# A change to a kernel

A Trainium2 kernel in raw Bass. Each change is traced through the code before it is run; then its result is given, and at the end why.

## The inputs

From the reference program:

~~~python
D_MODEL = 1024
BATCH = 1
SEQ = 1024
DEPTH = 1
CHUNK = 64
D_MIX = D_MODEL
ATTN_WIDTH = D_MIX // 2
HGRN_WIDTH = D_MIX - ATTN_WIDTH
ATTN_HEAD_DIM = 64
ATTN_HEADS = ATTN_WIDTH // ATTN_HEAD_DIM
HGRN_HEAD_DIM = 128
HGRN_HEADS = HGRN_WIDTH // HGRN_HEAD_DIM
LEFT_CHUNKS = 8
BAND = (LEFT_CHUNKS + 1) * CHUNK
REL_CLIP = 128
N_REL = 2 * REL_CLIP + 1
D_FF = 2816
RMS_EPS = 1e-6
PROJ_SIZES = (ATTN_WIDTH, ATTN_WIDTH, ATTN_WIDTH, HGRN_WIDTH, HGRN_WIDTH, HGRN_WIDTH, HGRN_WIDTH)
PROJ_COLS = sum(PROJ_SIZES)
PROJ_SPLITS = tuple(int(v) for v in np.cumsum(PROJ_SIZES)[:-1])
kernel_name = "hybrid_chunk_attn_hgrn2_macaron"
_drawn_inputs = setup_inputs
def setup_inputs(seed: int = 0) -> dict:
    key = jax.random.key(seed)
    ks = jax.random.split(key, 20)
    f32 = jnp.float32
    def w(k, shape, fan_in):
        return jax.random.normal(k, shape, f32) * (fan_in ** -0.5)
    def gain(k, shape):
        return 1.0 + 0.05 * jax.random.normal(k, shape, f32)
    return {
        "x": jax.random.normal(ks[0], (BATCH, SEQ, D_MODEL), f32),
        "ffn1_norm_g": gain(ks[1], (DEPTH, D_MODEL)),
        "ffn1_w_gate": w(ks[2], (DEPTH, D_MODEL, D_FF), D_MODEL),
        "ffn1_w_up": w(ks[3], (DEPTH, D_MODEL, D_FF), D_MODEL),
        "ffn1_w_down": w(ks[4], (DEPTH, D_FF, D_MODEL), D_FF),
        "mix_norm_g": gain(ks[5], (DEPTH, D_MODEL)),
        "w_in": w(ks[6], (DEPTH, D_MODEL, PROJ_COLS), D_MODEL),
        "attn_q_norm_g": gain(ks[7], (DEPTH, ATTN_HEAD_DIM)),
        "attn_k_norm_g": gain(ks[8], (DEPTH, ATTN_HEAD_DIM)),
        "attn_rel_bias": 0.1 * jax.random.normal(ks[9], (DEPTH, ATTN_HEADS, N_REL), f32),
        "hgrn_lower_bounds": 0.1 * jax.random.normal(ks[10], (DEPTH + 1, HGRN_WIDTH), f32),
        "hgrn_out_norm_g": gain(ks[11], (DEPTH, HGRN_HEAD_DIM)),
        "w_out": w(ks[12], (DEPTH, D_MIX, D_MODEL), D_MIX),
        "ffn2_norm_g": gain(ks[13], (DEPTH, D_MODEL)),
        "ffn2_w_gate": w(ks[14], (DEPTH, D_MODEL, D_FF), D_MODEL),
        "ffn2_w_up": w(ks[15], (DEPTH, D_MODEL, D_FF), D_MODEL),
        "ffn2_w_down": w(ks[16], (DEPTH, D_FF, D_MODEL), D_FF),
    }
def setup_inputs(seed=0):
    import zlib
    import numpy as np
    out = dict(_drawn_inputs(seed))
    spreads = {}
    factors = {'attn_q_norm_g': 8.0,
     'attn_k_norm_g': 8.0,
     'attn_rel_bias': 8.0,
     'hgrn_lower_bounds': 8.0,
     'hgrn_out_norm_g': 2.704,
     'ffn2_norm_g': 2.968}
    for name, (base, spread) in spreads.items():
        noise = np.random.default_rng([zlib.crc32(name.encode()), seed]).standard_normal(out[name].shape)
        drawn = base * np.exp(spread * noise) if base else spread * noise
        out[name] = __import__('jax').numpy.asarray(drawn.astype(out[name].dtype))
    for name, factor in factors.items():
        out[name] = (out[name] * factor).astype(out[name].dtype)
    return out
~~~

## The kernel

This version passes the check below. Parts that the changes do not touch are left out, as marked.

~~~python
from contextlib import ExitStack
import numpy as np
import concourse.bass as bass
from concourse import mybir
F32 = mybir.dt.float32
F32R = mybir.dt.float32r
U8 = mybir.dt.uint8
ALU = mybir.AluOpType
ACT = mybir.ActivationFunctionType
AX_X = mybir.AxisListType.X
P = 128
T = 1024
D = 1024
TT = T // P
KT = D // P
HALF = 512
# ... lines 17 to 19 left out
AH = 8
DH = 64
PROJ_OUTS = 8 * 7
HH = 4
CHUNK = 64
KEY_TILES = 5
BAND = KEY_TILES * P
# ... lines 27 to 30 left out
MASKED = -1.0e30
# ... lines 32 to 81 left out
UNITS = [[(7, 5, 0)], [(6, 5, 0)], [(5, 5, 0)], [(4, 5, 0)],
         [(3, 4, 0), (0, 1, 4 * P)], [(2, 3, 0), (1, 2, 3 * P)]]
NU = 2 * len(UNITS)
PAIRS = AH // 2
NV = NU * PAIRS
# ... lines 87 to 89 left out
OUT_STEPS = NU // 2
STEPS = NV // 2
CAT_ORDER = (4, 5, 6, 7, 0, 1, 2, 3)
def out_step(p, g):
    return OUT_STEPS * (p + 1) + (0 if g == 0 else 1 if p == PAIRS - 1 else 2)
def unit(v):
    return v // NU, v % 2, UNITS[(v % NU) // 2]
# ... lines 97 to 113 left out
def build(nc, x, ffn1_norm_g, ffn1_w_gate, ffn1_w_up, ffn1_w_down, mix_norm_g, w_in, attn_q_norm_g,
# ... lines 115 to 117 left out
    with ExitStack() as ctx:
        feat = nc.dram_tensor("feat_scratch", [2 * HH * P, T], F32, kind="Internal").ap()
        tok = nc.dram_tensor("tok_scratch", [T, 5, HALF], F32, kind="Internal").ap()
        ro_d = nc.dram_tensor("ro_scratch", [T, HALF], F32, kind="Internal").ap()
        bias_d = nc.dram_tensor("bias_scratch", [AH, P, BAND], F32, kind="Internal").ap()
        ext_d = nc.dram_tensor("ext_scratch", [AH, EXT], F32, kind="Internal").ap()
        hid_d = nc.dram_tensor("hid_scratch", [NPROD, NPAIR, P, HALF], F32, kind="Internal").ap()
        wd_d = nc.dram_tensor("wd_scratch", [4, NPAIR, P, HALF], F32, kind="Internal").ap()
        x_d = nc.dram_tensor("x_scratch", [T, D], F32, kind="Internal").ap()
        def keep(name, shape, dt=F32, where=ctx, side="left"):
            return where.enter_context(nc.sbuf_tensor(name, shape, dt, side=side))
        def sem(name):
            return ctx.enter_context(nc.semaphore(name))
        ident = keep("ident", [P, P])
# ... lines 132 to 137 stand in the diff
        qkg = keep("qkg", [P, 2])
        ssq = keep("ssq", [P, 2, 16])
        rsq = keep("rsq", [P, 2, 16])
        raw = keep("raw", [P, RING, 1024])
        whi = keep("whi", [P, RING, 1024], F32R)
# ... lines 143 to 158 left out
        with ExitStack() as c:
            hThi = keep("hThi", [P, KT, T], F32R, c)
            hTlo = keep("hTlo", [P, KT, T], F32R, c)
# ... lines 162 to 170 left out
        with ExitStack() as c:
            vin = keep("v_in", [P, 2, TT, P], where=c)
            qT = keep("qT", [P, 2, T], where=c)
            kT = keep("kT", [P, 2, T], where=c)
            bias = keep("bias", [P, 2, 2, BAND], where=c)
            S = keep("S", [P, SLOTS, BAND], where=c)
            Pr = keep("Pr", [P, SLOTS, BAND], where=c)
            PT = keep("PT", [P, SLOTS, BAND], where=c)
            used = 4 * (4 * T + 2 * TT * P + 4 * BAND + 3 * SLOTS * BAND)
            keep("clear_of_hT_and_y", [P, (4 * 2 * KT * T + 4 * 2 * D - used) // 4], where=c)
# ... lines 181 to 183 left out
            outT = keep("outT", [P, 2, T], where=c)
        with ExitStack() as c:
            fF = keep("fF", [P, T], where=c, side="right")
            fQ = keep("fQ", [P, T], where=c, side="right")
            hK = keep("hK", [P, T], where=c, side="right")
            hQ = keep("hQ", [P, T], where=c, side="right")
            hV = keep("hV", [P, TT, P], where=c, side="right")
            hG = keep("hG", [P, TT, P], where=c, side="right")
            tot = keep("tot", [P, T], where=c, side="right")
            aT = keep("aT", [P, T], where=c, side="right")
            kS = keep("kS", [P, TT, P], where=c, side="right")
            st = keep("st", [P, TT, P], where=c, side="right")
            mk = keep("mk", [P, (LEVELS - 1) * HALF], U8, c, "right")
            sso = keep("sso", [P, TT], where=c, side="right")
            rso = keep("rso", [P, TT], where=c, side="right")
        with ExitStack() as c:
            cat = keep("cat", [P, TT, D], where=c, side="right")
        qin = y[:, 1, :].rearrange("p (t c) -> p t c", t=TT)
        kin = gain[:, :].rearrange("p (t c) -> p t c", t=TT)
        relrow = aT[0:AH, 0:N_REL]
        extrow = kS[0:AH, :, :].rearrange("p a b -> p (a b)")[:, 0:EXT]
        def y_slot(R, t):
            return y[:, t % 2, :] if R == R_MIX else xs[:, t, :]
        def weight(buf, w, F):
            at = (w + 2 * F) % PLACES
            return buf[:, at // 2, at % 2 * HALF:(at % 2 + 1) * HALF]
        def raw_weight(w):
            e, i = WEIGHTS[w]
# ... lines 212 to 224 left out
        ps = ctx.enter_context(nc.psum_tensor("ps", [P, 8 * HALF], F32))
        def bank(b, n=HALF):
            return ps[:, b * HALF:b * HALF + n]
# ... lines 228 to 241 left out
        y_ready = sem("y_ready")
        turned = sem("turned")
# ... lines 244 to 279 left out
        proj_done = sem("proj_done")
        proj_evac = sem("proj_evac")
        proj_stored = [sem(f"proj_stored{s}") for s in range(2)]
# ... lines 283 to 308 left out
        rel_loaded = sem("rel_loaded")
        ext_step = sem("ext_step")
        ext_stored = sem("ext_stored")
        bias_stored = sem("bias_stored")
        qk_gain_loaded = sem("qk_gain_loaded")
        qk_gain_ready = sem("qk_gain_ready")
# ... lines 315 to 321 stand in the diff
        qk_rstd = sem("qk_rstd")
        qk_normed = sem("qk_normed")
        qk_turned = sem("qk_turned")
        qkT_ready = sem("qkT_ready")
        unit_scores = sem("unit_scores")
# ... lines 327 to 331 left out
        unit_out = sem("unit_out")
# ... lines 333 to 337 left out
        pool_passed = sem("pool_passed")
        block = ctx.enter_context(nc.Block())
        def wait_PT(eng, v):
            if by_scalar(v):
                eng.wait_ge(PT_by_scalar, (v + 1) // 3)
# ... lines 343 to 349 stand in the diff
        def _(sp):
            def piece(m, adv, src, shape):
                if m >= RING:
                    sp.wait_ge(split_lo, m - RING + 1 + adv)
                else:
                    sp.wait_ge(piece_ready, NPIECE - 3 + m if m < 3 else NPIECE - 4)
# ... lines 356 to 358 left out
                sp.dma_start(dst, src).then_inc(raw_loaded[slot(m)], 16)
            def gate_up(F, e, w_gate, w_up):
                if e >= 2:
                    sp.wait_ge(w_ready, NW * F + (weight_no(e - 2, S4) if e > 2 else weight_no(0, 3)) + 1)
                elif F:
                    sp.wait_ge(split_lo, P_OUT + PIECES_OUT)
# ... lines 365 to 367 left out
                for r, w in enumerate((wg, wu)):
                    dst = raw[:, 2 * (e % 2) + r, :].rearrange("p (k c) -> p k c", k=KT)
                    sp.dma_start(dst, w[:, :, f * P:(f + 1) * P]).then_inc(gu_loaded[e % 2], 16)
            def load_down(F, k, w_down):
                if k:
                    sp.wait_ge(wd_stored, 64 * (NPAIR * F + k))
                else:
                    sp.wait_ge(t34_ready, 4 * F + 4)
                for half in range(2):
                    f = k + NPAIR * half
                    dst = wdb[:, 2 * half:2 * half + 2, :].rearrange("p a c -> p (a c)")
                    sp.dma_start(dst, w_down[0][f * P:(f + 1) * P, :]).then_inc(wd_loaded, 16)
            def store_down_sums(F, k):
                sp.wait_ge(wd_sums, 4 * (NPAIR * F + k) + 4)
                for a in range(4):
                    sp.dma_start(wd_d[a, k], wdb[:, a, :]).then_inc(wd_stored, 16)
            def store_hid(F, e, i):
                sp.wait_ge(hid_ready, 2 * FT * F + 2 * e + (2 if i == A22 else 1))
                sp.dma_start(hid_d[i, e // 2], hid[:, e % 2, 1 if i == A22 else 0, :])\
                  .then_inc(hid_stored[i], 16)
            def store_hid_sum(F, k, i):
                at = {S3: 1, S1: 2, S2: 3, S4: 4}[i]
                sp.wait_ge(hid_sums, 4 * (NPAIR * F + k) + at)
                src = {S3: hidS[:, :], S1: hid[:, 0, 1, :], S2: hid[:, 0, 0, :], S4: hid[:, 1, 0, :]}[i]
                sp.dma_start(hid_d[i, k], src).then_inc(hid_stored[i], 16)
            def down_piece(F, n, w_down):
                i, k = n // NPAIR, n % NPAIR
                if n >= RAW_RING:
                    sp.wait_ge(piece_ready, NPIECE * F + n - RAW_RING + 1)
                elif n < 2:
                    sp.wait_ge(w_ready, NW * F + weight_no(FT - 2, S4) + 1)
                elif n < 4:
                    sp.wait_ge(w_ready, NW * (F + 1))
                else:
                    sp.wait_ge(prod_done, SEQ * (F + 1))
                if k == 0:
                    sp.wait_ge(hid_stored[i], 16 * NPAIR * (F + 1))
                    if i == 1:
                        sp.wait_ge(wd_stored, 64 * NPAIR * (F + 1))
                dst = raw_piece(n)
                here = piece_loaded[n % RAW_RING]
                sp.dma_start(dst[:, 0:HALF], hid_d[i, k]).then_inc(here, 16)
# ... lines 410 to 414 left out
                sp.dma_start(dst[:, HALF:D], src).then_inc(here, 16)
            def ffn(F, w_gate, w_up, w_down, x_src):
# ... lines 417 to 438 left out
                for n in range(8, NPIECE):
                    down_piece(F, n, w_down)
                    if n >= 12 and n % 2 == 0 and (n - 12) // 2 < TT:
                        t = (n - 12) // 2
                        if t == 0:
                            for i in range(NPROD):
                                sp.wait_ge(hid_stored[i], 16 * NPAIR * (F + 1))
                        sp.dma_start(xs[:, t, :], x_src[t * P:(t + 1) * P, :]).then_inc(x_loaded[t], 16)
                    if F and n == 46:
                        for tt in range(4):
                            sp.wait_ge(taken, EVACS + 8 + tt + 1)
                            sp.dma_start(out[0, tt * P:(tt + 1) * P, 0:HALF], xs[:, tt, 0:HALF])\
                              .then_inc(out_stored, 16)
            for t in range(4):
                sp.dma_start(xs[:, t, :], x[0, t * P:(t + 1) * P, :]).then_inc(x_loaded[t], 16)
            gate_up(0, 0, ffn1_w_gate, ffn1_w_up)
            for t in range(4, TT):
                sp.dma_start(xs[:, t, :], x[0, t * P:(t + 1) * P, :]).then_inc(x_loaded[t], 16)
# ... lines 457 to 460 left out
                for q in range(4):
                    piece(n0 + q, adv, wi[q][:, :, ds(col, HALF)], 2)
            mix_group(3 * HALF, P_MIX, 0)
            with sp.Fori(0, 3) as n:
                mix_group(HALF * n + 4 * HALF, P_MIX + 4, 4 * n)
# ... lines 466 to 474 stand in the diff
                sp.wait_ge(x_added, TT + t + 1)
                sp.dma_start(x_d[t * P:(t + 1) * P, :], xs[:, t, :]).then_inc(x_saved[t], 16)
            ffn(1, ffn2_w_gate, ffn2_w_up, ffn2_w_down, x_d)
            for t in range(4, TT):
                sp.wait_ge(taken, EVACS + 20 + t - 4 + 1)
                sp.dma_start(out[0, t * P:(t + 1) * P, :], xs[:, t, :]).then_inc(out_stored, 16)
            for t in range(4):
                sp.wait_ge(taken, EVACS + 24 + t + 1)
                sp.dma_start(out[0, t * P:(t + 1) * P, HALF:D], xs[:, t, HALF:D]).then_inc(out_stored, 16)
            sp.wait_ge(out_stored, 16 * 12)
        @block.tensor
        def _(pe):
# ... lines 487 to 491 left out
            def turn_tile(R, t):
                r = TT * R + t
                if R == R_CAT:
                    if t == 0:
                        pe.wait_ge(head_out, 2 * PAIRS - 1)
# ... lines 497 to 501 left out
                else:
                    pe.wait_ge(y_ready, TT * norm_no(R) + t + 1)
# ... lines 504 to 519 left out
                for k in range(KT):
                    mm = pe.transpose(ps[:, c0 + k * P:c0 + (k + 1) * P],
                                      src[:, k * P:(k + 1) * P], ident[:, :])
                mm.then_inc(turned, 1)
# ... lines 524 to 601 left out
            def group(n0, advn, feature, hook):
                base = P_MIX + 4 * n0
                for o in range(8):
                    idx = 8 * n0 + o
                    if idx >= 4:
                        pe.wait_ge(proj_evac, idx - 3 + 8 * advn)
# ... lines 608 to 626 left out
                    mm.then_inc(proj_done, 1)
                    hook(2 * o + 1)
            def hgrn(j):
                def hook(at):
                    if at in LEVEL_AT:
                        L = LEVEL_AT[at]
                        pe.wait_ge(scaled, 9 * j + L + 1)
                        if L == 0:
                            pe.wait_ge(ro_ready, j + 1)
                            for c in range(TT):
                                mm = pe.matmul(ps[:, c * P:(c + 1) * P], hK[:, c * P:(c + 1) * P],
                                               fQ[:, c * P:(c + 1) * P], start=True, stop=True)
                        else:
# ... lines 640 to 644 left out
                            for c in range(TT):
                                mm = pe.matmul(
                                    ps[:, b * HALF + c * 64:b * HALF + (c + 1) * 64],
                                    hK[:, c * P:(c + 1) * P], q[:, c, :, 1, :], start=True, stop=True)
                        mm.then_inc(scores_done, 1)
                    elif at == TURN_AT:
                        pe.wait_ge(scaled, 9 * j + 9)
                        for c in range(TT):
                            mm = pe.transpose(ps[:, c * P:(c + 1) * P], hK[:, c * P:(c + 1) * P], ident[:, :])
                        mm.then_inc(k_turned, 1)
                    elif at == OUTER_AT:
# ... lines 656 to 658 left out
                        for c in range(TT - 1):
                            mm = pe.matmul(ps[:, 2 * HALF + c * P:2 * HALF + (c + 1) * P],
                                           kS[:, c, :], hV[:, c, :], start=True, stop=True)
                        mm.then_inc(outer_done, 1)
                    elif at == READ_AT:
                        pe.wait_ge(state_step, 7 * j + 7)
                        for c in range(TT):
                            dst = ps[:, c * P:(c + 1) * P]
# ... lines 667 to 683 left out
            with pe.Fori(0, HH - 1) as j:
                group(3, j, False, hgrn(j))
            def turn_qk(p, w, b):
                pe.wait_ge(qk_normed, 2 * p + w + 1)
                for t in range(TT):
                    mm = pe.transpose(ps[:, b * HALF + t * P:b * HALF + (t + 1) * P],
                                      (qin, kin)[w][:, t, :], ident[:, :])
                mm.then_inc(qk_turned, 2)
            last_head = hgrn(HH - 1)
            def last_hook(at):
                last_head(at)
                if at == OUTER_AT:
                    pe.wait_ge(proj_evac, 54)
                    turn_qk(0, 0, 4)
                if at == READ_AT:
                    turn_qk(0, 1, 2)
            group(3 + HH - 1, 0, False, last_hook)
            def scores(w):
                p, _, parts = unit(2 * w)
# ... lines 703 to 708 stand in the diff
                last = [None, None]
                for t, n, c0 in parts:
                    lo = (t - n + 1) * P
                    for c, m in ((c0, min(n * P, HALF - c0)), (HALF, c0 + n * P - HALF)):
# ... lines 713 to 719 stand in the diff
                last[0].then_inc(unit_scores, 1)
                last[1].then_inc(unit_scores, 1)
            def turn(v):
                pe.wait_ge(unit_exp, v + 1)
                if v:
                    wait_PT(pe, v - 1)
                else:
                    pe.wait_ge(qkT_ready, 2)
                for c in range(KEY_TILES):
                    mm = pe.transpose(ps[:, 4 * HALF + c * P:4 * HALF + (c + 1) * P],
                                      Pr[:, v % SLOTS, c * P:(c + 1) * P], ident[:, :])
                mm.then_inc(unit_turned, 1)
            def values(w):
                p, _, parts = unit(2 * w)
                wait_PT(pe, 2 * w)
                wait_PT(pe, 2 * w + 1)
                if 2 * w % NU == 0:
# ... lines 737 to 744 stand in the diff
                        for hd in range(2):
                            rows = slice(hd * DH, (hd + 1) * DH)
                            mm = pe.matmul(ps[rows, b:b + P], vin[:, p % 2, t - n + 1 + c, rows],
                                           PT[:, (2 * w + hd) % SLOTS, c0 + c * P:c0 + (c + 1) * P],
                                           start=(c == 0), stop=(c == n - 1))
                mm.then_inc(unit_out, 2)
            def wait_half_bank(what, p, n):
                if what == "qk":
                    if n:
                        pe.wait_ge(qkT_ready, 4 * p + n)
                    elif p > 1:
                        pe.wait_ge(head_out, 2 * (p - 2) + 2)
                elif n == 0:
                    if p < PAIRS - 1:
                        pe.wait_ge(qkT_ready, 4 * p + 8)
# ... lines 760 to 763 left out
            def turn_half(p, n):
                pe.wait_ge(qk_normed, 2 * p + n // 2 + 1)
                wait_half_bank("qk", p, n)
                for t in range(4):
                    mm = pe.transpose(ps[:, 7 * HALF + t * P:7 * HALF + (t + 1) * P],
                                      (qin, kin)[n // 2][:, 4 * (n % 2) + t, :], ident[:, :])
                mm.then_inc(qk_turned, 1)
            def turn_out(p, g):
                pe.wait_ge(outT_ready, NU * p + (NU - 4 if g == 0 else NU))
                wait_half_bank("out", p, g)
                for t in range(4):
                    c0 = (4 * (1 - g) + t) * P
                    b = 7 * HALF
                    mm = pe.transpose(ps[:, b + t * P:b + (t + 1) * P],
                                      outT[:, p % 2, c0:c0 + P], ident[:, :])
                mm.then_inc(out_turned, 1)
            def halves(w, place):
                p, step = w // OUT_STEPS, w % OUT_STEPS
                if place == 0:
                    for g in range(2):
                        for q in range(PAIRS - 1 if g else PAIRS):
                            if out_step(q, g) == w:
                                turn_out(q, g)
                if p + 1 < PAIRS:
# ... lines 788 to 803 left out
            turn_out(PAIRS - 1, 1)
            for h in range(2):
                for t in range(TT):
# ... lines 807 to 809 left out
                    if h == 0 and t == 1:
                        pe.wait_ge(head_out, 2 * PAIRS)
# ... lines 812 to 834 left out
        def _(act):
            def split(m, adv=0):
# ... lines 837 to 840 left out
                act.activation(whi[:, s, :], raw[:, s, :], ACT.Copy).then_inc(split_hi, 1)
            def square(R, t):
# ... lines 843 to 852 left out
                if R == R_FFN2 and t == 0:
                    act.wait_ge(qk_ss, 2 * PAIRS)
                act.activation(junk[:, :], xs[:, row, :], ACT.Square,
                               accum_out=ss[:, q:q + 1]).then_inc(ss_ready, 1)
            def hT_hi(R, t):
                r = TT * R + t
                act.wait_ge(turned, r + 1)
                c0 = turn_bank(R, t) * HALF
                if R == R_CAT:
                    if t == 0:
                        act.wait_ge(unit_out, NV)
# ... lines 864 to 866 left out
                src = ps[:, c0:c0 + D].rearrange("p (k c) -> p k c", k=KT)
                act.activation(hThi[:, :, t * P:(t + 1) * P], src, ACT.Copy).then_inc(hT_hi_ready, 1)
            def keep_turned(R, t):
                F = R // R_FFN2
                c0 = turn_bank(R, t) * HALF
                act.wait_ge(turned, TT * R + t + 1)
                act.activation(xs[:, t, :], ps[:, c0:c0 + D], ACT.Copy).then_inc(z_copied, 1)
# ... lines 874 to 876 left out
                act.activation(hThi[:, k0:KT, t * P:(t + 1) * P], src, ACT.Copy).then_inc(hT_hi_ready, 1)
            def t1_hi(F, j):
                act.wait_ge(t1_made, 4 * F + j + 1)
                act.activation(hThi[:, 0:4, HALF + j * P:HALF + (j + 1) * P],
                               xs[:, 4 + j, 0:HALF].rearrange("p (k c) -> p k c", k=4), ACT.Copy)\
                   .then_inc(t1_hi_ready, 1)
            def t2_hi(F, j):
                act.wait_ge(t2_made, 4 * F + j + 1)
                act.activation(hXhi[:, 8:12, j * P:(j + 1) * P],
                               xs[:, 4 + j, HALF:D].rearrange("p (k c) -> p k c", k=4), ACT.Copy)\
                   .then_inc(t2_hi_ready, 1)
            def t34_hi(F, j):
                act.wait_ge(t34_made, 4 * F + j + 1)
                act.activation(hXhi[:, 0:8, j * P:(j + 1) * P],
                               xs[:, j, :].rearrange("p (k c) -> p k c", k=8), ACT.Copy)\
                   .then_inc(t34_hi_ready, 1)
            def weight_hi(F, w):
# ... lines 894 to 902 left out
                act.activation(weight(whi, w, F), raw_weight(w), ACT.Copy).then_inc(w_hi_ready, 1)
            def keep_plain(F, i):
# ... lines 905 to 908 left out
                act.activation(dst, bank(PLAIN_BANK[i]), ACT.Copy).then_inc(plain_kept, 1)
            def keep_first(F, e):
# ... lines 911 to 915 left out
                act.activation(gu_s[:, e % 2, :], bank(4 * (e % 2)), ACT.Copy).then_inc(first_kept, 1)
# ... lines 917 to 940 left out
            def piece_hi(F, n):
# ... lines 942 to 947 left out
                act.activation(whi[:, s, :], raw_piece(n), ACT.Copy).then_inc(piece_hi_ready, 1)
            def loads_of(s):
                return (NPIECE - s + RAW_RING - 1) // RAW_RING
            def used(group, q, advn=0):
                if q < 3:
                    act.wait_ge(piece_used, 3 * group + q + 1 + 3 * advn)
                elif group < 7:
                    act.wait_ge(proj_done, 8 * group + 8 + 8 * advn)
                else:
                    act.wait_ge(row_done, 8 * (group - 7) + 8)
            act.dma_start(gain[:, :], ffn1_norm_g[0:1, :].to_broadcast([P, D])).then_inc(gain1_loaded, 16)
# ... lines 959 to 1009 left out
            def evac(n0, advn, o, func):
                idx = 8 * n0 + o
                act.wait_ge(proj_done, idx + 1 + 8 * advn)
                if idx >= 2:
                    act.wait_ge(proj_stored[o % 2], 16 * (idx // 2) + 64 * advn)
                if func == ACT.Sigmoid:
# ... lines 1016 to 1018 left out
                    act.activation(stage(o), stage(o), ACT.Identity, scale=lb[:, 1, f:f + 1],
                                   bias=lb[:, 0, f:f + 1]).then_inc(proj_evac, 1)
                else:
                    act.activation(stage(o), bank(4 + o % 4), func).then_inc(proj_evac, 1)
            def store(n0, advn, o, feature):
                idx = 8 * n0 + o
                act.wait_ge(proj_evac, idx + 1 + 8 * advn)
# ... lines 1026 to 1029 left out
                else:
                    dst = tok[o * P:(o + 1) * P, ds(n0 - 2 + advn, 1), :].rearrange("p a c -> p (a c)")
                act.dma_start(dst, stage(o)).then_inc(proj_stored[o % 2], 16)
            def group(n0, advn, func, feature=False, head=None, first_head=False, square_at=()):
                for o in range(7):
                    evac(n0, advn, o, func)
                    store(n0, advn, o, feature)
                    if o in square_at:
                        square_qk(0, square_at.index(o))
                if head is not None:
                    if not first_head:
                        act.wait_ge(ro_gated, head)
                    act.wait_ge(k_turned, head + 2)
                    act.activation(kS[:, :, :].rearrange("p a b -> p (a b)"), ps[:, 0:1024], ACT.Copy)\
                       .then_inc(k_rows, 1)
# ... lines 1045 to 1050 stand in the diff
                    act.wait_ge(read_done, head + 2)
                    act.wait_ge(read_ss, head + 1)
                    if square_at:
                        act.wait_ge(qk_ss, 2)
                    act.wait_ge(ss_ready, 2 * TT)
                    act.activation(junk[:, :], ps[:, 0:1024], ACT.Square).then_inc(read_sq, 1)
            def square_qk(p, w):
                act.wait_ge(qk_loaded[w], 16 * p + 16)
                if p == 0 and w == 0:
                    act.wait_ge(read_ss, HH)
                else:
# ... lines 1062 to 1067 stand in the diff
            act.wait_ge(lb_ready, 1)
            group(1, 0, ACT.Sigmoid, True)
            group(2, 0, ACT.Copy)
            group(3, 0, ACT.Silu, head=0, first_head=True)
# ... lines 1072 to 1081 stand in the diff
                act.activation((qT, kT)[w][:, p % 2, h * HALF:(h + 1) * HALF], bank(7), ACT.Copy,
                               scale=qkg[:, w:w + 1]).then_inc(qkT_ready, 1)
            def keep_out(w):
                p, _, parts = unit(2 * w)
                act.wait_ge(unit_out, 2 * w + 2)
                if p >= 2 and 2 * w % NU == 0:
                    act.wait_ge(out_turned, 2 * (p - 2) + 2)
                for q, (t, n, c0) in enumerate(parts):
# ... lines 1090 to 1098 stand in the diff
                    p, hd, parts = unit(v)
                    act.wait_ge(unit_max, v + 1)
                    if v >= SLOTS:
                        act.wait_ge(unit_turned, v - SLOTS + 1)
                    if p >= 2 and v % NU == 0:
                        act.wait_ge(rcp_ready, 2 * (p - 2) + 2)
                    for t, n, c0 in parts:
                        last = act.activation(Pr[:, v % SLOTS, c0:c0 + n * P], S[:, v % SLOTS, c0:c0 + n * P],
                                              ACT.Exp, scale=-1.0, bias=nmax[:, hd, t:t + 1],
                                              accum_out=psumr[:, p % 2, hd, t:t + 1])
                    last.then_inc(unit_exp, 1)
                if 2 <= v < NV + 2 and by_scalar(v - 2):
                    act.wait_ge(unit_turned, v - 1)
                    if v - 2 >= SLOTS:
                        act.wait_ge(unit_out, v - 1 - SLOTS)
                    act.activation(PT[:, (v - 2) % SLOTS, :], ps[:, 4 * HALF:4 * HALF + BAND], ACT.Copy)\
# ... lines 1115 to 1117 left out
                if v < NV - NU and v % NU in SQUARE_AT:
                    square_qk(v // NU + 1, SQUARE_AT.index(v % NU))
                if v < NV - NU:
                    for n in range(4):
                        if TURN_QK_AT[n][2] == v % NU:
                            take_half(v // NU + 1, n)
# ... lines 1124 to 1157 left out
        def _(dve):
# ... lines 1159 to 1163 left out
            def normalise(R, t):
# ... lines 1165 to 1171 left out
                if t >= 2 and R == R_MIX:
                    dve.wait_ge(turned, TT * R + t - 1)
# ... lines 1174 to 1176 left out
                dve.scalar_tensor_tensor(y_slot(R, t), xs[:, row, :], rstd[:, q:q + 1], gain[:, :],
                                         ALU.mult, ALU.mult).then_inc(y_ready, 1)
            def hT_lo(R, t):
# ... lines 1180 to 1187 left out
                src = xs[:, t, k0 * P:D] if R in (R_FFN1, R_FFN2) else ps[:, c0:c0 + D]
# ... lines 1189 to 1203 left out
            def t34(F, j):
                first = xs[:, j, :].rearrange("p (h c) -> p h c", h=2)
                dve.wait_ge(t2_made, 4 * F + j + 1)
                dve.tensor_tensor(first, xs[:, 4 + j, HALF:D].unsqueeze(1).to_broadcast([P, 2, HALF]), first,
# ... lines 1208 to 1227 left out
            def weight_sums(F, e):
# ... lines 1229 to 1233 left out
                else:
                    dve.wait_ge(y_ready, TT * norm_no(R_FFN2 if F else R_FFN1) + TT)
# ... lines 1236 to 1402 left out
            for L in range(LEVELS - 1):
                m = bass.AP(tot, L * 64, [list(tot[:, :].ap[0]), [0, TT], [1, 64]])
# ... lines 1405 to 1409 left out
            dve.tensor_copy(extrow[:, 0:n_far], relrow[:, N_REL - 1:N_REL].to_broadcast([AH, n_far]))\
# ... lines 1411 to 1413 left out
            dve.tensor_scalar(qkg[:, 0:1], qkg[:, 0:1], DH ** -0.5, None, ALU.mult).then_inc(qk_gain_ready, 1)
# ... lines 1415 to 1421 left out
            def head(j, prepare=None):
# ... lines 1423 to 1427 left out
                def keep_scores(L):
# ... lines 1429 to 1431 left out
                    if L == 0:
                        dst = aT[:, :].rearrange("p (c t) -> p c t", c=TT)
                        src = ps[:, 0:1024].rearrange("p (c t) -> p c t", c=TT)
# ... lines 1435 to 1451 left out
                before, size = fF[:, :], T
                used = 0
                for L in range(2, LEVELS + 1):
# ... lines 1455 to 1458 left out
                    nb = T // (2 * s)
                    after = tot[:, used:used + nb]
                    used += nb
                    dve.wait_ge(scores_done, 8 * j + L)
                    link(dve.tensor_tensor(kk[:, :, 0, :], kk[:, :, 0, :],
                                           tt[:, :, 1:2].to_broadcast([P, nb, s]), ALU.mult))
                    link(dve.tensor_tensor(qq[:, :, 1, :], qq[:, :, 1, :],
                                           tt[:, :, 0:1].to_broadcast([P, nb, s]), ALU.mult))
# ... lines 1467 to 1470 left out
                    if prepare and L >= 5:
                        prepare[L - 5]()
                dve.wait_ge(outer_done, j + 1)
                for c in range(TT - 1):
                    kv = ps[:, 2 * HALF + c * P:2 * HALF + (c + 1) * P]
# ... lines 1476 to 1478 left out
                        dve.wait_ge(state_step, 7 * j + c)
                        dve.scalar_tensor_tensor(st[:, c + 1, :], st[:, c, :], before[:, c:c + 1], kv,
                                                 ALU.mult, ALU.add).then_inc(state_step, 1)
                for q in range(4):
                    split(P_MIX + 16 + q, 4 * j)
# ... lines 1484 to 1489 stand in the diff
                   .then_inc(ro_ready, 1)
            per_head = 1 + 3 * 7
            dve.wait_ge(ext_stored, 16)
            dve.nop().then_inc(read_ss, 1)
            dve.nop().then_inc(ro_ready, 1)
            with dve.Fori(0, HH - 1) as j:
                head(j)
            def sum_qk(p, w):
                dve.wait_ge(qk_sq, 2 * p + w + 1)
                dve.tensor_reduce(ssq[:, w, :], junk[:, :].rearrange("p (g d) -> p g d", d=DH), AX_X,
                                  ALU.add).then_inc(qk_ss, 1)
            def norm_qk(p, w):
                dve.wait_ge(qk_rstd, 2 * p + w + 1)
                v = (qin, kin)[w].rearrange("p t (h d) -> p (t h) d", d=DH)
                r = rsq[:, w, :].unsqueeze(2).to_broadcast([P, 16, DH])
                dve.tensor_tensor(v, v, r, ALU.mult).then_inc(qk_normed, 1)
            head(HH - 1, [lambda: sum_qk(0, 0), lambda: norm_qk(0, 0), lambda: sum_qk(0, 1),
                          lambda: norm_qk(0, 1)])
            def head_output(p, g):
                tiles = slice(4 * (1 - g), 4 * (1 - g) + 4)
                dve.wait_ge(unit_exp, NU * p + (NU if g else NU - 4))
# ... lines 1511 to 1513 left out
                r = rcp[:, p % 2, :, tiles].rearrange("p h t -> p t h").unsqueeze(3).to_broadcast([P, 4, 2, DH])
                dve.tensor_tensor(cat[:, tiles, p * P:(p + 1) * P].rearrange("p t (h d) -> p t h d", d=DH),
                                  bank(7).rearrange("p (t h d) -> p t h d", t=4, d=DH), r, ALU.mult)\
                   .then_inc(head_out, 1)
            dve.wait_ge(proj_done, PROJ_OUTS)
            for v in range(NV + 4):
                if v < NV:
# ... lines 1521 to 1527 stand in the diff
                        b = score_bank(v) * HALF
                        last = dve.tensor_tensor_reduce(
                            S[:, v % SLOTS, c0:c0 + n * P], ps[:, b + c0:b + c0 + n * P],
# ... lines 1531 to 1536 stand in the diff
                        dve.wait_ge(unit_out, v - 1 - SLOTS)
                    dve.tensor_copy(PT[:, (v - 2) % SLOTS, :], ps[:, 4 * HALF:4 * HALF + BAND])\
                       .then_inc(PT_by_vector, 1)
                if v < NV - NU:
                    if v % NU in SUM_AT:
                        sum_qk(v // NU + 1, SUM_AT.index(v % NU))
                    if v % NU in NORM_AT:
                        norm_qk(v // NU + 1, NORM_AT.index(v % NU))
                for p in range(PAIRS):
                    for g in range(2):
                        if (p, g) != (PAIRS - 1, 1) and 2 * out_step(p, g) == v:
                            if p == 0 and g == 0:
                                dve.wait_ge(ro_stored, 16 * HH)
                            head_output(p, g)
            hT_lo(R_CAT, 0)
            head_output(PAIRS - 1, 1)
# ... lines 1553 to 1590 left out
            for n in range(8, SEQ):
                after_product(1, n)
            for n in range(NPIECE):
                down(1, n)
            for t in range(4):
                take(1, 6, t)
# ... lines 1597 to 1602 stand in the diff
                    q = TT * norm_no(R) + t
                    pool.wait_ge(ss_ready, q + 1)
                    pool.tensor_scalar(rstd[:, q:q + 1], ss[:, q:q + 1], 1.0 / D, EPS, ALU.mult, ALU.add)\
                        .then_inc(var_ready, 1)
                    pool.wait_ge(var_ready, q + 1)
                    pool.tensor_tensor(rstd[:, q:q + 1], rstd[:, q:q + 1], mhalf[:, 0:1], ALU.pow)\
# ... lines 1609 to 1654 left out
            pool.dma_start(gn[:, :], hgrn_out_norm_g[0:1, :].to_broadcast([P, P])).then_inc(gn_loaded, 16)
            pool.dma_start(qkg[0:DH, 0:1], attn_q_norm_g.rearrange("a d -> d a"),
                           allow_slow_non_contiguous=True).then_inc(qk_gain_loaded, 16)
            pool.dma_start(qkg[DH:P, 0:1], attn_q_norm_g.rearrange("a d -> d a"),
                           allow_slow_non_contiguous=True).then_inc(qk_gain_loaded, 16)
            pool.dma_start(qkg[0:DH, 1:2], attn_k_norm_g.rearrange("a d -> d a"),
                           allow_slow_non_contiguous=True).then_inc(qk_gain_loaded, 16)
            pool.dma_start(qkg[DH:P, 1:2], attn_k_norm_g.rearrange("a d -> d a"),
# ... lines 1663 to 1665 left out
            pool.dma_start(gain[:, :], mix_norm_g[0:1, :].to_broadcast([P, D])).then_inc(gain_loaded, 16)
            u_adds(0)
            rms(R_MIX)
            def stored(n):
                for s in range(2):
                    pool.wait_ge(proj_stored[s], 64 * n)
# ... lines 1672 to 1674 left out
            def load_v(j):
                pool.dma_start(hV[:, :, :], tok[:, 0, ds(j * P, P)].rearrange("(t p) c -> p t c", p=P))\
                    .then_inc(v_loaded, 16)
            def load_g(j):
                pool.dma_start(hG[:, :, :], tok[:, 1, ds(j * P, P)].rearrange("(t p) c -> p t c", p=P))\
# ... lines 1680 to 1692 left out
                pool.wait_ge(gate_gained, j + 1)
                pool.tensor_tensor(hG[:, :, :], hG[:, :, :], kS[:, :, :], ALU.mult).then_inc(ro_gated, 1)
                pool.wait_ge(ro_gated, j + 1)
                pool.dma_start(ro_d[:, ds(j * P, P)].rearrange("(t p) c -> p t c", p=P), hG[:, :, :])\
                    .then_inc(ro_stored, 16)
            pool.wait_ge(taken, EVACS)
            pool.wait_ge(piece_ready, NPIECE)
            pool.wait_ge(u_added, 12)
            pool.dma_start(tot[:, 0:(LEVELS - 1) * 64], masks).then_inc(mask_loaded, 16)
            pool.dma_start(relrow, attn_rel_bias[0]).then_inc(rel_loaded, 16)
            pool.wait_ge(ext_step, 3)
            pool.dma_start(ext_d, extrow).then_inc(ext_stored, 16)
# ... lines 1705 to 1710 stand in the diff
            load_v(0)
            with pool.Fori(0, HH - 1) as j:
                pool.wait_ge(scores_done, 8 * j + 1)
                pool.wait_ge(scaled, 9 * j + 3)
                load_fq(j + 1)
                read_rms(j)
                stored(4)
                load_g(j)
                pool.wait_ge(read_done, j + 2)
# ... lines 1720 to 1741 stand in the diff
                    pool.wait_ge(qk_ss, n + 1)
                    pool.tensor_scalar(rsq[:, w, :], ssq[:, w, :], 1.0 / DH, EPS, ALU.mult, ALU.add)\
                        .then_inc(qk_var, 1)
# ... lines 1745 to 1773 stand in the diff
                qk_rms(p)
            pool.wait_ge(qk_turned, 4 * PAIRS)
            pool.dma_start(gain[:, :], ffn2_norm_g[0:1, :].to_broadcast([P, D])).then_inc(gain_loaded, 16)
            rms(R_FFN2)
            ffn(1)
# ... lines 1779 to 1782 left out
def kernel(**inputs):
# ... lines 1784 to 1791 left out
    out = nc.dram_tensor("out", (1, T, D), F32, kind="ExternalOutput").ap()
# ... lines 1793 to 1795 left out
~~~

## The check

Each version is built for the chip and then run in the instruction-level simulator with its race detector on. The run must end, and the outputs must be finite and agree with the reference within bounds. A version can fail by a data race, a semaphore race, a deadlock, NaN or inf, wrong values, a read of memory that it has not written, or a refusal by the build. The simulator fills memory that was never written with NaN and refuses most reads of bytes that still belong to an earlier tile.

## Change 1, to the kernel above

~~~diff
--- before.py
+++ after.py
@@ -132,6 +132,7 @@
         ss = keep("ss", [P, 3 * TT])
         rstd = keep("rstd", [P, 3 * TT])
         mhalf = keep("mhalf", [P, 16])
+        masked = keep("masked", [CHUNK, CHUNK])
         lbs = keep("lbs", [P, 2, HH])
         lb = keep("lb", [P, 3, HH])
         gn = keep("gn", [P, P])
@@ -315,7 +316,7 @@
         qk_loaded = [sem(f"{w}_loaded") for w in "qk"]
         av_loaded = [sem(f"av_loaded{p}") for p in range(2)]
         bias_loaded = sem("bias_loaded")
-        bias_masked = sem("bias_masked")
+        mask_made = sem("mask_made")
         qk_sq = sem("qk_sq")
         qk_ss = sem("qk_ss")
         qk_var = sem("qk_var")
@@ -343,7 +344,7 @@
             else:
                 eng.wait_ge(PT_by_vector, v + 1 - (v + 1) // 3)
         def score_bank(v):
-            return 2 * ((v + 1) % 2)
+            return 6 if v == 1 else 2 * ((v + 1) % 2)
         def norm_no(R):
             return R if R < R_CAT else 2
         @block.sync
@@ -466,9 +467,43 @@
             with sp.Fori(0, 3) as n:
                 mix_group(HALF * n, P_MIX + 16, 4 * n)
             wo = w_out[0].rearrange("(q k p) c -> q p k c", p=P, k=2)
-            for h in range(2):
+            def out_pieces(h):
                 for q in range(4):
                     piece(P_OUT + 4 * h + q, 0, wo[q][:, :, h * HALF:(h + 1) * HALF], 2)
+            def stored(n):
+                for s in range(2):
+                    sp.wait_ge(proj_stored[s], 64 * n)
+            def load_qk(p):
+                for w in range(2):
+                    sp.dma_start((qin, kin)[w], tok[:, 2 + w, p * P:(p + 1) * P]
+                                 .rearrange("(t p) c -> p t c", p=P)).then_inc(qk_loaded[w], 16)
+            def load_bias(p):
+                sp.dma_start(bias[:, p % 2, :, :], bias_d[2 * p:2 * p + 2].rearrange("h t s -> t h s"))\
+                  .then_inc(bias_loaded, 16)
+            def load_v(p):
+                sp.dma_start(vin[:, p % 2, :, :], tok[:, 4, p * P:(p + 1) * P]
+                             .rearrange("(t p) c -> p t c", p=P)).then_inc(av_loaded[p % 2], 16)
+            out_pieces(0)
+            stored(6)
+            sp.wait_ge(y_ready, 2 * TT)
+            sp.wait_ge(turned, 2 * TT)
+            load_qk(0)
+            sp.wait_ge(bias_stored, 48)
+            sp.wait_ge(proj_done, PROJ_OUTS)
+            load_bias(0)
+            load_bias(1)
+            sp.wait_ge(qk_turned, 4)
+            load_qk(1)
+            stored(7)
+            load_v(0)
+            load_v(1)
+            out_pieces(1)
+            for p in range(2, PAIRS):
+                sp.wait_ge(qk_turned, 4 * p)
+                load_qk(p)
+                sp.wait_ge(unit_out, NU * (p - 1))
+                load_bias(p)
+                load_v(p)
             for e in range(2):
                 gate_up(1, e, ffn2_w_gate, ffn2_w_up)
             for t in range(TT):
@@ -703,6 +738,8 @@
                 if w:
                     pe.wait_ge(unit_max, 2 * w)
                 else:
+                    pe.wait_ge(proj_evac, PROJ_OUTS)
+                if w == 1:
                     pe.wait_ge(ro_ready, HH + 1)
                 if 2 * w % NU == 0:
                     pe.wait_ge(qkT_ready, 4 * p + 4)
@@ -713,7 +750,7 @@
                         if c >= c0 and m > 0:
                             for hd in range(2):
                                 rows = slice(hd * DH, (hd + 1) * DH)
-                                b = score_bank(hd) * HALF
+                                b = score_bank(2 * w + hd) * HALF
                                 last[hd] = pe.matmul(ps[:, b + c:b + c + m], qT[rows, p % 2, t * P:(t + 1) * P],
                                                      kT[rows, p % 2, lo + c - c0:lo + c - c0 + m],
                                                      start=True, stop=True)
@@ -737,8 +774,6 @@
                     pe.wait_ge(av_loaded[p % 2], 16 + 16 * (p // 2))
                 if w:
                     pe.wait_ge(outT_ready, 2 * w)
-                else:
-                    pe.wait_ge(proj_evac, PROJ_OUTS)
                 for q, (t, n, c0) in enumerate(parts):
                     b = 6 * HALF + q * P
                     for c in range(n):
@@ -1045,6 +1080,10 @@
                 for q in range(4):
                     used(n0, q, advn)
                     split(P_MIX + 4 * n0 + 4 + q, 4 * advn)
+                    if q == 2 and square_at:
+                        act.wait_ge(proj_done, PROJ_OUTS)
+                        act.wait_ge(qk_gain_ready, 1)
+                        take_qk(0, 4)
                 evac(n0, advn, 7, func)
                 store(n0, advn, 7, feature)
                 if head is not None:
@@ -1062,6 +1101,10 @@
                     act.wait_ge(qk_ss, 2 * p + w)
                 act.activation(junk[:, :], (qin, kin)[w].rearrange("p a b -> p (a b)"),
                                ACT.Square).then_inc(qk_sq, 1)
+            def take_qk(w, b):
+                act.wait_ge(qk_turned, 2 * w + 2)
+                act.activation((qT, kT)[w][:, 0, :], ps[:, b * HALF:b * HALF + T], ACT.Copy,
+                               scale=qkg[:, w:w + 1]).then_inc(qkT_ready, 2)
             group(0, 0, ACT.Silu, True)
             act.wait_ge(lb_diff, 1)
             act.activation(lb[:, 0, :], lb[:, 2, :], ACT.Sigmoid).then_inc(lb_sig, 1)
@@ -1072,10 +1115,6 @@
             with act.Fori(1, HH - 1) as j:
                 group(3, j, ACT.Copy, head=j)
             group(3 + HH - 1, 0, ACT.Copy, head=HH - 1, square_at=(2, 4))
-            def take_qk(w, b):
-                act.wait_ge(qk_turned, 2 * w + 2)
-                act.activation((qT, kT)[w][:, 0, :], ps[:, b * HALF:b * HALF + T], ACT.Copy,
-                               scale=qkg[:, w:w + 1]).then_inc(qkT_ready, 2)
             def take_half(p, n):
                 w, h = n // 2, n % 2
                 act.wait_ge(qk_turned, 4 * p + n + 1)
@@ -1090,9 +1129,6 @@
                     b = 6 * HALF + q * P
                     last = act.activation(outT[:, p % 2, t * P:(t + 1) * P], ps[:, b:b + P], ACT.Copy)
                 last.then_inc(outT_ready, 2)
-            act.wait_ge(proj_done, PROJ_OUTS)
-            act.wait_ge(qk_gain_ready, 1)
-            take_qk(0, 4)
             take_qk(1, 2)
             for v in range(NV + 4):
                 if v < NV:
@@ -1484,6 +1520,9 @@
                 dve.wait_ge(read_sq, j + 1)
                 dve.tensor_reduce(sso[:, :], junk[:, :].rearrange("p (c v) -> p c v", c=TT), AX_X,
                                   ALU.add).then_inc(read_ss, 1)
+                if not prepare:
+                    read_out(j)
+            def read_out(j):
                 dve.wait_ge(read_rstd, j + 1)
                 dve.tensor_tensor(kS[:, :, :], ps[:, 0:1024].rearrange("p (c v) -> p c v", c=TT),
                                   rso[:, :].unsqueeze(2).to_broadcast([P, TT, P]), ALU.mult)\
@@ -1521,7 +1560,7 @@
                     p, hd, parts = unit(v)
                     dve.wait_ge(unit_scores, v + 1)
                     if v % NU == 0:
-                        dve.wait_ge(bias_masked, 4 * p + 4)
+                        dve.wait_ge(bias_loaded, 16 * p + 16)
                     if v >= SLOTS:
                         dve.wait_ge(unit_exp, v - SLOTS + 1)
                     for t, n, c0 in parts:
@@ -1531,6 +1570,8 @@
                             bias[:, p % 2, hd, BAND - n * P:BAND], -1.0, 3.0e38, ALU.add, ALU.min,
                             nmax[:, hd, t:t + 1])
                     last.then_inc(unit_max, 1)
+                if v == 1:
+                    read_out(HH - 1)
                 if 2 <= v < NV + 2 and not by_scalar(v - 2):
                     dve.wait_ge(unit_turned, v - 1)
                     if v - 2 >= SLOTS:
@@ -1597,6 +1638,7 @@
         @block.gpsimd
         def _(pool):
             pool.memset(mhalf[:, :], -0.5).then_inc(mhalf_set, 1)
+            pool.memset(masked[:, :], MASKED).then_inc(mask_made, 1)
             pool.wait_ge(mhalf_set, 1)
             def rms(R):
                 for t in range(TT):
@@ -1705,6 +1747,13 @@
             pool.wait_ge(ext_stored, 16)
             skew = bass.AP(ext_d.tensor, P - 1, [[EXT, AH], [-1, P], [1, BAND]])
             pool.dma_start(bias_d, skew).then_inc(bias_stored, 16)
+            pool.wait_ge(mask_made, 1)
+            pool.wait_ge(bias_stored, 16)
+            corner = masked[:, :].unsqueeze(1).to_broadcast([CHUNK, AH, CHUNK])
+            pool.dma_start(bias_d[:, CHUNK:P, 0:CHUNK].rearrange("h t s -> t h s"), corner)\
+                .then_inc(bias_stored, 16)
+            pool.dma_start(bias_d[:, 0:CHUNK, BAND - CHUNK:BAND].rearrange("h t s -> t h s"), corner)\
+                .then_inc(bias_stored, 16)
             stored(2)
             load_fq(0)
             stored(3)
@@ -1720,22 +1769,6 @@
                 load_v(j + 1)
                 finish(j)
                 pool.wait_ge(ro_stored, 16 * j + 16)
-            def load_qk(p):
-                for w in range(2):
-                    pool.dma_start((qin, kin)[w], tok[:, 2 + w, p * P:(p + 1) * P]
-                                   .rearrange("(t p) c -> p t c", p=P)).then_inc(qk_loaded[w], 16)
-            def load_bias(p):
-                pool.dma_start(bias[:, p % 2, :, :], bias_d[2 * p:2 * p + 2].rearrange("h t s -> t h s"))\
-                    .then_inc(bias_loaded, 16)
-            def load_v(p):
-                pool.dma_start(vin[:, p % 2, :, :], tok[:, 4, p * P:(p + 1) * P]
-                               .rearrange("(t p) c -> p t c", p=P)).then_inc(av_loaded[p % 2], 16)
-            def mask_bias(p):
-                pool.wait_ge(bias_loaded, 16 * p + 16)
-                for hd in range(2):
-                    pool.memset(bias[CHUNK:P, p % 2, hd, 0:CHUNK], MASKED).then_inc(bias_masked, 1)
-                    pool.memset(bias[0:CHUNK, p % 2, hd, BAND - CHUNK:BAND], MASKED).then_inc(bias_masked, 1)
-                pool.wait_ge(bias_masked, 4 * p + 4)
             def qk_rms(p):
                 for w in range(2):
                     n = 2 * p + w
@@ -1745,29 +1778,13 @@
                     pool.wait_ge(qk_var, n + 1)
                     pool.tensor_tensor(rsq[:, w, :], rsq[:, w, :], mhalf[:, 0:16], ALU.pow).then_inc(qk_rstd, 1)
             stored(6)
-            pool.wait_ge(y_ready, 2 * TT)
-            pool.wait_ge(turned, 2 * TT)
-            load_qk(0)
             load_g(HH - 1)
             qk_rms(0)
-            pool.wait_ge(bias_stored, 16)
-            pool.wait_ge(proj_done, PROJ_OUTS)
-            load_bias(0)
             read_rms(HH - 1)
-            stored(7)
-            load_v(0)
             pool.wait_ge(read_rstd, HH)
-            mask_bias(0)
             finish(HH - 1)
             for p in range(1, PAIRS):
-                pool.wait_ge(qk_turned, 4 * p)
-                load_qk(p)
-                if p >= 2:
-                    pool.wait_ge(unit_out, NU * (p - 1))
-                load_bias(p)
-                load_v(p)
-                mask_bias(p)
-                if p == 1:
+                if p == 2:
                     pool.wait_ge(ro_stored, 16 * HH)
                     pool.dma_start(cat[:, :, HALF:D], ro_d.rearrange("(t p) c -> p t c", p=P))\
                         .then_inc(cat_loaded, 16)
~~~

### Trace

1. The hunks, in order.
 - `masked` [64,64] F32 is added in SBUF. `bias_masked` becomes `mask_made`.
 - `score_bank(1)` becomes 6, so unit 1 uses banks 6 and 7.
 - SP takes over `load_qk`, `load_bias` and `load_v` from Pool, between `out_pieces(0)` and `out_pieces(1)` and afterwards. It touches qin, kin, `bias`, `vin`, `qk_loaded`, `bias_loaded` and `av_loaded`.
 - PE `scores`: w=0 waits for `proj_evac` 56, and w=1 waits for `ro_ready` HH+1. The bank follows `2 * w + hd`. `values` loses its `proj_evac` wait.
 - ACT: `take_qk(0, 4)` moves into the last `group`, after q == 2.
 - DVE: `read_out` is split from `head`, and head 3's part runs after unit 1. The bias wait becomes `bias_loaded >= 16 * p + 16`.
 - Pool: `masked` is memset, two corner DMAs write into `bias_d`, the loads and `mask_bias` go away, and the `cat` load moves to p == 2.

2. Corner mask. `pool.memset(masked...)` raises `mask_made` to 1, and Pool waits for it. It also waits for `bias_stored` 16, so the skew DMA has landed before either corner is written. The corners are rows 64..127, columns 0..63 and rows 0..63, columns 576..639, which are disjoint. Source and destination are both [64, 8, 64], and the source's zero step is a permitted repeat. Both corners increment `bias_stored`, and SP waits for 48, the sum of all three DMAs. That count cannot be met early. The masked areas match the removed memsets.

3. Does SP's new order stall? Piece `P_OUT + 3` waits for `split_lo` to reach `P_OUT + 4 - RING`; RING's value is left out. `raw` has slots up to `2 * (e % 2) + r` = 3, so RING is at least 4 and the threshold is at most P_OUT. Head 2 splits `P_MIX + 16 + q` at offset 8, thus P_MIX+24..27. There are 7 mix groups of 4, which puts the last mix piece at P_MIX+27. Head 2 therefore releases `out_pieces(0)`, and `load_qk(0)` can go before head 3's `sum_qk`. `out_pieces(1)` needs head 3's splits, which do not need `out_pieces(1)`.

4. `take_qk(0, 4)` in ACT. Before it, evac o=0..6 brings `proj_evac` to 55, and PE's `turn_qk(0, 0, 4)` asks for 54. `square_qk` at o=2 and o=4 has been issued, so Pool's `qk_rms(0)` and DVE's prepare calls can progress. PE's last product waits at its start for `proj_evac` 52. The writes to `qT`, over the old hThi area, follow `proj_done` 56. ACT reads banks 4 and 5, while the output still to be evacuated is in bank 7. `qkT_ready` still totals 4 after `take_qk(1, 2)`. No cycle appears in the printed lines.

5. Banks of units 0 and 1. Unit 0 writes banks 2 and 3 after `qkT_ready` 4, so the transposed k has been taken. Unit 1 writes banks 6 and 7 after `proj_evac` 56, so the projections are out. Head 3's readout remains in banks 0 and 1 until `read_out(HH - 1)`, which DVE runs at v=1. `scores(1)` uses `score_bank(2)` = 2 and `score_bank(3)` = 0, behind `unit_max` 2 and `ro_ready` HH+1. Does DVE then wait on something behind it? It waits for `read_rstd` HH, which Pool issues from `read_rms(HH - 1)`, and that no longer follows any bias load. `values(0)` writes bank 6 after both PT waits, which come after unit 1's scores were consumed.

6. Bank 7 at p=1: `wait_half_bank("qk", 1, 0)` has no wait, and unit 1's scores now occupy the bank. `turn_half` needs `qk_normed` 3. That comes from `norm_qk(1, 0)` inside the DVE unit loop. The exact `NORM_AT` and the placement of `halves` are left out, so this place cannot be finished on the page. It carries no finding.

7. Removed Pool waits, first `load_v`. `load_v(0)` and `load_v(1)` increment `av_loaded[0]` and `av_loaded[1]`, separate semaphores. p=2 reuses `av_loaded[0]` only after `unit_out` 12, which `values` reaches having already waited for its 16. `load_qk(1)` follows `qk_turned` 4, which implies both `qk_loaded` waits were passed. These counts are orderly.

8. `load_bias`. SP executes `load_bias(0)` then `load_bias(1)` with nothing between them. Each is `.then_inc(bias_loaded, 16)` on the one semaphore. Previously Pool waited for `bias_loaded` 16 in `mask_bias(0)` before it could reach `load_bias(1)`; that wait is gone. DVE at v=0 waits `bias_loaded >= 16`. Could increments of the second DMA meet it? Both may be in flight at once. The Trainium skill's DMA page (DMA: Bandwidth & Descriptors) says that a transfer's increments come engine by engine, that completion is not FIFO per issuing queue, and that two in-flight DMAs sharing a semaphore can fill a count before the first has fully landed. For example, ten engines finishing the p=0 load and six engines that are already through the p=1 load make 16, with part of `bias[:, 0]` not yet written. Issue on one SP queue does not close this.

9. Is there another ordering? The first wait between those loads and their reader is `sp.wait_ge(qk_turned, 4)`, which comes after both are issued. PE's `unit_scores` says nothing about bias. Nothing else reads `bias_loaded`. So unit 0's `tensor_tensor_reduce` reads `bias[:, 0, ...]` guarded by an ambiguous count.

10. Later bias loads. `by_scalar` is printed only through its counts, `(v + 1) // 3`, which mark v = 2, 5, 8, 11. `load_bias(2)` needs `unit_out` 12. That needs PT of unit 10, copied by DVE in iteration 12, after its wait for 32 there. `load_bias(3)` needs `unit_out` 24, hence PT of unit 22 in DVE iteration 24, after the wait for 48. Those two are ordered; only the p=0 / p=1 pair is exposed.

11. The `cat` load at p == 2 still follows `ro_stored` 64, and DVE's first `head_output` also waits for `ro_stored` 64. Pool's `finish(HH - 1)` precedes it. No deadlock shows.

12. Weighing. The bank moves, the corner mask and the early `take_qk` hold in the printed lines. The fault is `bias_loaded` at 16, which either of two unordered DMAs can help satisfy. It is met at DVE's v=0, before any output. The companion data hazard on `bias[:, 0]` stems from the same wait, and the semaphore ambiguity is expected to be reported first. The forecast is a semaphore race.

Verdict before the run: it fails with a semaphore race (chance of passing: 8 in 100).

### Result

The version failed with a semaphore race.

~~~text
SemaphoreRace: DVE (I-15048) waits for semaphore $229 bias_loaded >= 16, which can be met by SP (I-728) (incremented it to 16) and also by SP (I-729) (incremented it to 32): on hardware the wait may pass after either.
~~~

## Trying a fix

Steps 8 and 9 found this: SP I-728 and I-729 are likely `load_bias(0)` and `load_bias(1)`, and either can meet DVE's `bias_loaded >= 16`. The repair must order the second load behind 16; an SP wait does so without another semaphore. No other printed load repeats the slip.

~~~diff
--- before.py
+++ after.py
@@ -492,4 +492,5 @@
             sp.wait_ge(proj_done, PROJ_OUTS)
             load_bias(0)
+            sp.wait_ge(bias_loaded, 16)
             load_bias(1)
             sp.wait_ge(qk_turned, 4)
~~~

The increments to 32 now come after all those that make 16, so DVE's wait has one meaning. SP's new wait depends only on a DMA already issued, so it adds no cycle, semaphore or space. The later bias loads stay ordered by `unit_out`. The remaining risk is a fault that the race hid, chiefly bank 7 between unit 1's scores and `turn_half(1, 0)`, whose placement is left out; `qk_normed` 3 likely comes late enough. Chance of passing: 84 in 100.

The patched version passed the check.

The run confirms that one SP wait removes the race; the patched version was not run on a chip. The patch cures the fault but adds more order than needed: `load_bias(0)` and `load_bias(1)` no longer overlap, and `load_qk(1)` waits too. The try says that the repair "must order the second load behind 16"; in fact one semaphore per `p % 2`, as with `av_loaded`, would also do, with DVE's wait counted as for `av_loaded`. `NORM_AT` is left out, so that `qk_normed` 3 comes late enough for bank 7 rests on lines that are not printed.

## Why change 1 failed

The deciding rule stands in the message and in the Trainium skill's DMA page: while two DMAs can be in flight on one semaphore, a count below their total does not name the DMA that filled it, and the issuing queue does not order completion. Before the change, the wait in `mask_bias(0)` kept the loads apart, and DVE waited for `bias_masked`. On a chip, DVE could read stale bytes of `bias[:, 0, ...]`, so a run there may be harmed (not run).

The trace in hindsight. The forecast was right, by the true cause. Step 8 decided it, and step 10 recounts correctly that the loads for p=2 and p=3 were already ordered. Step 6 stopped at left-out lines (`NORM_AT`, the placement of `halves`), and step 3 took RING as at least 4 from the slots of `raw`. The patched version keeps the bank moves, the early `take_qk` and the order of the SP loads, and it passed, so the check found no fault in them together; no run tested one of them alone. The data hazard of step 12 comes from the same wait, and the patched version does not have it.

To carry over. When DMA loads move to another queue, or a step between them is removed, list the waits that step held, and check whether two loads can now be in flight on one semaphore while a reader waits for the lower count.
